# A change to a kernel

A Trainium2 kernel in raw Bass for eight cores. Each change is traced through the code before it is run; then its result is given, and at the end why.

## The inputs

From the reference program:

~~~python
D_MODEL = 2048
BATCH = 4
SEQ = 4096
DEPTH = 1
MIX_WIDTH = D_MODEL
HEAD_DIM = 128
ATTN_WIDTH = MIX_WIDTH // 2
ATTN_HEADS = ATTN_WIDTH // HEAD_DIM
POOL_WIDTH = MIX_WIDTH - ATTN_WIDTH
POOL_WINDOWS = (2, 4, 8, 16)
POOL_GROUPS = len(POOL_WINDOWS)
POOL_GROUP_WIDTH = POOL_WIDTH // POOL_GROUPS
IN_WIDTH = 3 * ATTN_WIDTH + POOL_WIDTH
MOBA_BLOCK = 256
MOBA_TOPK = 3
Q_CHUNK = 64
REL_BUCKETS = 32
REL_MAX_DIST = 1024
D_FF = 256 * ((8 * D_MODEL // 3 + 255) // 256)
CONV_WIDTH = 3
EPS = 1e-6
NEG = -1e30
def setup_inputs(seed: int = 0) -> dict:
    key = jax.random.key(seed)
    ks = jax.random.split(key, 16)
    f32 = jnp.float32
    nrm = lambda k, shape, s: jax.random.normal(k, shape, f32) * s
    return {
        'x': nrm(ks[0], (BATCH, SEQ, D_MODEL), 1.0),
        'attn_norm_g': 1.0 + nrm(ks[1], (DEPTH, D_MODEL), 0.02),
        'w_in': nrm(ks[2], (DEPTH, D_MODEL, IN_WIDTH), D_MODEL ** -0.5),
        'q_norm_g': 1.0 + nrm(ks[3], (DEPTH, HEAD_DIM), 0.02),
        'k_norm_g': 1.0 + nrm(ks[4], (DEPTH, HEAD_DIM), 0.02),
        'rel_bias': nrm(ks[5], (ATTN_HEADS, REL_BUCKETS), 0.5),
        'pool_w': nrm(ks[6], (DEPTH, POOL_GROUPS, POOL_GROUP_WIDTH, POOL_GROUP_WIDTH), POOL_GROUP_WIDTH ** -0.5),
        'pool_scale': 1.0 + nrm(ks[7], (DEPTH, POOL_WIDTH), 0.1),
        'w_out': nrm(ks[8], (DEPTH, MIX_WIDTH, D_MODEL), MIX_WIDTH ** -0.5),
        'ffn_norm_g': 1.0 + nrm(ks[9], (DEPTH, D_MODEL), 0.02),
        'w_up': nrm(ks[10], (DEPTH, D_MODEL, 2 * D_FF), D_MODEL ** -0.5),
        'conv_w': nrm(ks[11], (DEPTH, CONV_WIDTH, 2 * D_FF), CONV_WIDTH ** -0.5),
        'conv_b': nrm(ks[12], (DEPTH, 2 * D_FF), 0.01),
        'w_down': nrm(ks[13], (DEPTH, D_FF, D_MODEL), D_FF ** -0.5),
    }
~~~

## The kernel

This version passes the check below. Parts that the changes do not touch are left out, as marked.

~~~python
import math
import numpy as np
import concourse.bass as bass
import concourse.mybir as mybir
from contextlib import ExitStack
from concourse.bass_utils import run_bass_kernel_spmd
F32 = mybir.dt.float32
BF16 = mybir.dt.bfloat16
AF = mybir.ActivationFunctionType
ALU = mybir.AluOpType
AX = mybir.AxisListType
D = 2048
S = 4096
HD = 128
NH = 8
DFF = 5632
NJ = DFF // 128
EPS = 1e-6
BIG = 32768.0
NWIN = 4
HALO = 17
HW = HALO + 512
SEG = 514
NQT = 17
QTW = NQT * 128
NQ = 4 * 512 + 8
NSEG = 2
GW = 512
GU = NSEG * SEG
CH = 343
GC = 3 * CH
RC = (2, 516)
STRIP = 1920
NKH = 28
def WS(s):
    return 512 + 1024 * s
def build_program():
    nc = bass.Bass("TRN2", target_bir_lowering=False)
    pe, act, dve, pool, sp = nc.tensor, nc.scalar, nc.vector, nc.gpsimd, nc.sync
    def din(name, shape, dt=F32):
        return nc.dram_tensor(name, list(shape), dt, kind="ExternalInput").ap()
# ... lines 42 to 56 left out
    strip_d = din("strip", [NH, 128, STRIP])
# ... lines 58 to 63 left out
    out_d = nc.dram_tensor("out", [16, 128, 2048], F32, kind="ExternalOutput").ap()
    kT_s = nc.dram_tensor("kT_s", [NH, 128, S], BF16, kind="Internal").ap()
    qT_s = nc.dram_tensor("qT_s", [NH, 128, NQ], BF16, kind="Internal").ap()
    v_s = nc.dram_tensor("v_s", [NH, 128, 32, 128], BF16, kind="Internal").ap()
    strip_s = nc.dram_tensor("strip_s", [NH, 128, STRIP], BF16, kind="Internal").ap()
    mk_s = nc.dram_tensor("mk_s", [NH, 4, 16, 512], BF16, kind="Internal").ap()
    mkh_s = nc.dram_tensor("mkh_s", [NH, 16, 8], BF16, kind="Internal").ap()
    mT_s = nc.dram_tensor("mT_s", [6, 128, 8, CH], BF16, kind="Internal").ap()
    x1_s = nc.dram_tensor("x1_s", [24, 128, 4, CH], F32, kind="Internal").ap()
    hn2_s = nc.dram_tensor("hn2_s", [12, 128, 4, CH], BF16, kind="Internal").ap()
    top = ExitStack()
    uid = [0]
    def sb(name, shape, dt, stack=top):
        uid[0] += 1
        return stack.enter_context(nc.sbuf_tensor("sb%d_%s" % (uid[0], name), list(shape), dt))
    def sem(name, stack=top):
        return stack.enter_context(nc.semaphore(name))
    pp = [top.enter_context(nc.psum_tensor("pp%d" % i, [128, 1024], F32)) for i in range(4)]
    ppb = [p.bitcast(BF16) for p in pp]
    ps = [pp[b // 2][:, 512 * (b % 2):512 * (b % 2) + 512] for b in range(8)]
    ps7b = ppb[3][:, 1024:2048]
    ones_b = sb("ones_b", [128, 128], BF16)
# ... lines 86 to 97 left out
    nb31 = sb("nb31", [128, 8], F32)
    base = (nc.sbuf_base + 31) // 32 * 32
    def at(name, shape, dt, off):
        return nc.alloc_sbuf_tensor_at(name, list(shape), dt, offset=base + off)
# ... lines 102 to 119 left out
    def load_constants():
        sp.dma_start(out=gqk[:], in_=gqk_d).then_inc(d_cs, 16)
        sp.dma_start(out=pscale[:], in_=pscale_d).then_inc(d_cs, 16)
        sp.dma_start(out=bias31[:], in_=bias31_d).then_inc(d_cs, 16)
        sp.dma_start(out=flag[:], in_=flag_d).then_inc(d_cs, 16)
        sp.dma_start(out=g2T[:], in_=g2T_d).then_inc(d_cs, 16)
        sp.dma_start(out=cw[:], in_=cw_d).then_inc(d_cs, 16)
        sp.dma_start(out=cb[:], in_=cb_d).then_inc(d_cs, 16)
    dve.memset(ones_b[:], 1.0).then_inc(s_one, 1)
    dve.memset(epsc[:], EPS).then_inc(s_one, 1)
    dve.memset(zcol[:], 0.0).then_inc(s_one, 1)
    s_stage = sem("s_stage")
    nstage = [0]
    def stage_end():
        nstage[0] += 1
        for e in (pe, act, dve, pool, sp):
            e.drain().then_inc(s_stage, 1)
        for e in (pe, act, dve, pool, sp):
            e.wait_ge(s_stage, 5 * nstage[0])
    def stage1():
        hnO = at("hnO", [128, 16, NWIN * HW], BF16, 0)
        W = [at("W%d" % i, [128, 4, 16, 128], BF16, 67712 + 16384 * i) for i in range(4)]
# ... lines 142 to 148 left out
        sqx = [at("sqx%d" % i, [128, 4, 256], BF16, 199808 + 2048 * i) for i in range(2)]
# ... lines 150 to 168 left out
        poolw_b = at("poolw_b", [128, 4, 2, 256], BF16, 178048)
        d_x = [sem("d_x%d" % i) for i in range(8)]
        d_w = [sem("d_w%d" % i) for i in range(16)]
        d_stg = [sem("d_stg%d" % i) for i in range(3)]
        d_vst = [sem("d_vst%d" % i) for i in range(2)]
        d_mst = [sem("d_mst%d" % i) for i in range(2)]
        raw = at("raw", [128, 480], F32, 206720)
        sx = at("sx", [128, 480], BF16, 208640)
        d_bl, d_bs = sem("d_bl"), sem("d_bs")
        s_bs = sem("s_bs")
        d_late, d_pw = sem("d_late"), sem("d_pw")
        s_sx = sem("s_sx")
        s_ss = sem("s_ss")
        s_rx = sem("s_rx")
        s_hn = sem("s_hn")
        s_cp = sem("s_cp")
        s_mm = sem("s_mm")
        s_evd = sem("s_evd")
        s_eva = sem("s_eva")
# ... lines 188 to 205 left out
        extra = {}
        def after(U, st):
            extra.setdefault(U, []).append(st)
        def plan_norm(c, t_sq, t_rs, t_hn):
            for a in range(2):
                i = 2 * c + a
                for p in range(4):
                    after(t_sq[a][p], ("sq", i, p))
                    after(t_sq[a][p] + 1, ("ss", i, p))
                after(t_rs[a], ("rs", i))
                for p in range(4):
                    after(t_hn[a][p], ("hn", i, p))
                if i + 2 < 16:
                    after(t_hn[a][3], ("x", i + 2))
            if c % 2 == 0:
                after(t_hn[1][3], ("cp", c // 2))
        plan_norm(1, ((2, 2, 3, 3), (4, 4, 5, 5)), (4, 6), ((4, 4, 5, 5), (6, 6, 7, 7)))
        plan_norm(2, (range(18, 22), range(22, 26)), (22, 26), ((24, 24, 25, 25), (27, 28, 29, 30)))
        for c in range(3, 8):
            B = 32 + 16 * (c - 3)
            plan_norm(c, (range(B + 1, B + 5), range(B + 5, B + 9)), (B + 5, B + 9),
                      (range(B + 6, B + 10), range(B + 10, B + 14)))
        steps += [("x", 0), ("x", 1), ("w", 0)]
        for a in range(2):
            for p in range(4):
                steps += [("sq", a, p), ("ss", a, p)]
            steps.append(("rs", a))
            steps += [("hn", a, p) for p in range(4)] + [("x", 2 + a)]
        steps += [("w", 1), ("cp", 0), ("w", 2), ("w", 3)]
        for j in range(32):
            after(16 + 3 * j, ("bl", j))
            after(18 + 3 * j, ("bs", j))
        u = 0
        last_u = {}
        pend = None
        def flush():
            if pend is not None:
                steps.append(pend)
# ... lines 244 to 315 left out
        NA = n_a
        n_d = 0
        dve_at = {}
        for st in steps:
# ... lines 320 to 322 left out
        def unit_read(e, v):
            if ev[v][0] == "d":
                e.wait_ge(s_evd, dve_at[v])
            else:
                e.wait_ge(s_eva, ev[v][1])
        def hn_of(c):
            return hnX[:, :, :] if c % 2 == 0 else hnO[:, :, HW * (c // 2) + HALO:HW * (c // 2) + HW]
        def prog_sp():
            for st in steps:
# ... lines 332 to 354 left out
                        sp.dma_start(out=v_s[4 * si:4 * si + 4, :, 4 * c:4 * c + 4, :].rearrange("h p t d -> p h (t d)"),
                                     in_=vst[vn % 2][:].rearrange("p h t d -> p h (t d)")).then_inc(d_vst[vn % 2], 16)
                elif st[0] == "bl":
                    j = st[1]
                    if j:
                        sp.wait_ge(s_bs, j)
                    sp.dma_start(out=raw[:], in_=strip_d[j // 4, :, 480 * (j % 4):480 * (j % 4) + 480]).then_inc(d_bl, 16)
                elif st[0] == "bs":
                    j = st[1]
                    sp.wait_ge(s_bs, j + 1)
                    sp.dma_start(out=strip_s[j // 4, :, 480 * (j % 4):480 * (j % 4) + 480], in_=sx[:]).then_inc(d_bs, 16)
                elif st[0] == "late":
                    sp.wait_ge(s_mm, last_u[6, 3] + 1)
                    sp.wait_ge(s_cp, 4)
                    sp.dma_start(out=gmask[:], in_=gmask_d).then_inc(d_late, 16)
                    sp.dma_start(out=own[:], in_=own_d).then_inc(d_late, 16)
                    sp.dma_start(out=corr[:], in_=corr_d).then_inc(d_late, 16)
# ... lines 372 to 378 left out
                elif st[0] == "ready":
# ... lines 380 to 384 left out
                        sp.wait_ge(d_mst[i], 192)
                        sp.wait_ge(d_vst[i], 128)
                    sp.wait_ge(d_qs[0], 16)
                    sp.dma_start(out=kTh[0][:], in_=kT_s[0]).then_inc(d_k[0], 16)
                    sp.dma_start(out=vh[0][:, :, 0:128], in_=v_s[0]).then_inc(d_v[0], 16)
                    sp.dma_start(out=qTh[0][:], in_=qT_s[0]).then_inc(d_q[0], 16)
                    sp.wait_ge(d_bs, 512)
                    sp.dma_start(out=strip[0][:], in_=strip_s[0]).then_inc(d_st[0], 16)
                elif st[0] == "mask":
                    h = st[1]
                    sp.wait_ge(s_mc, h + 1)
                    sp.dma_start(out=mk_s[h].rearrange("(a s) n q -> (s n q) a", a=2).rearrange("(p q) a -> p a q", q=128),
                                 in_=mkT[h % 2][:]).then_inc(d_mk[h % 2], 16)
                    sp.dma_start(out=mkh_s[h], in_=mkh[h % 2][0:16, :]).then_inc(d_mk[h % 2], 16)
        def prog_pool():
            pool.dma_start(out=ident_b[:], in_=ident_d).then_inc(d_cp, 16)
            for st in steps:
                if st[0] == "w":
                    x = st[1]
                    if x == 0:
                        pool.wait_ge(d_x[7], 16)
                    elif x == 2:
                        pool.wait_ge(d_x[7], 32)
                    elif x >= 4:
                        pool.wait_ge(s_mm, last_u[7, x - 4] + 1)
                    for a in range(4):
                        src = w_v[x - 2, :, 4 * a:4 * a + 4, :] if x in (2, 3) else w_kpq[x if x < 2 else x - 2, :, a, :, :]
                        dst = Wv[x - 2][:, 4 * a:4 * a + 4, :] if x in (2, 3) else W[x % 4][:, a, :, :]
                        pool.dma_start(out=dst, in_=src).then_inc(d_w[4 * (x % 4) + a], 16)
                elif st[0] == "cp":
                    s = st[1]
                    pool.wait_ge(s_hn, 8 * (2 * s + 1))
                    pool.tensor_copy(out=hnO[:, :, HW * s:HW * s + HALO], in_=hnX[:, :, 512 - HALO:512]).then_inc(s_cp, 1)
                elif st[0] == "late":
                    pool.wait_ge(s_hn, 64)
                    pool.dma_start(out=poolw_b[:], in_=pool_w.rearrange("g (kh p) c -> p g kh c", p=128)).then_inc(d_pw, 16)
        def prog_pe():
            pe.wait_ge(s_one, 3)
            for st in steps:
                if st[0] == "ss":
                    _, i, p = st
                    pe.wait_ge(s_sx, 4 * i + p + 1)
                    if p == 0 and i >= 2:
                        pe.wait_ge(s_rx, 2 * (i - 2) + 1)
                    for b in range(4):
                        ins = pe.matmul(ps[6][:, 256 * (i % 2):256 * (i % 2) + 256], ones_b[:], sqx[p % 2][:, b, :],
                                        start=(p == 0 and b == 0), stop=(p == 3 and b == 3))
                    ins.then_inc(s_ss, 1)
                elif st[0] in ("k", "v", "p", "q"):
                    u = st[1]
                    if u >= 4:
                        unit_read(pe, u - 4)
                    bank = u % 4
# ... lines 438 to 487 left out
                elif st[0] == "qk":
# ... lines 489 to 491 left out
                    if kq >= 2:
                        pe.wait_ge(s_rd, kq - 1)
                    pe.matmul(ps[4 + kq % 2][:, 0:w], ones_b[:], sqb[kq % 2][:, 0:w], start=True, stop=True).then_inc(s_rot, 1)
                elif st[0] == "gate":
                    h = st[1]
# ... lines 497 to 514 left out
        for st in steps:
            if st[0] == "qk" and st[4] == 12:
                q_done[st[3]] = dve_at[st[1]]
        def prog_act():
            act.wait_ge(s_one, 3)
            for st in steps:
                if st[0] == "sq":
# ... lines 522 to 524 left out
                    if k >= 2:
                        act.wait_ge(s_ss, k - 1)
                    act.activation(out=sqx[p % 2][:], in_=xr[i % 2][:, 4 * p:4 * p + 4, :], func=AF.Square).then_inc(s_sx, 1)
                elif st[0] == "rs":
                    i = st[1]
# ... lines 530 to 532 left out
                    act.activation(out=xrs[i % 2][:], in_=ps[6][:, 256 * (i % 2):256 * (i % 2) + 256], func=AF.Ln,
                                   bias=epsc[:], scale=1.0 / D).then_inc(s_rx, 1)
                    act.wait_ge(s_rx, 2 * i + 1)
                    act.activation(out=xrs[i % 2][:], in_=xrs[i % 2][:], func=AF.Exp, bias=zcol[:], scale=-0.5
                                   ).then_inc(s_rx, 1)
                elif st[0] in ("k", "q"):
                    u, kq = st[1:3]
                    w = 8 if st[0] == "q" and st[4] == 4 else 512
                    act.wait_ge(s_mm, u + 1)
                    if kq >= 2:
                        act.wait_ge(s_rot, kq - 1)
                    act.activation(out=sqb[kq % 2][:, 0:w], in_=ps[u % 4][:, 0:w], func=AF.Square).then_inc(s_sq, 1)
                elif st[0] == "qk":
                    _, u, kq, h, c, _ = st
# ... lines 547 to 550 left out
                    act.activation(out=rr[kq % 2][:, 0:w], in_=ps[4 + kq % 2][:, 0:w], func=AF.Ln, bias=epsc[:],
                                   scale=1.0 / HD).then_inc(s_rd, 1)
                    act.wait_ge(s_rd, kq + 1)
                    act.activation(out=rr[kq % 2][:, 0:w], in_=rr[kq % 2][:, 0:w], func=AF.Exp, bias=zcol[:],
                                   scale=-0.5).then_inc(s_rr, 1)
                elif st[0] == "p":
                    _, u, t, n, na = st
# ... lines 558 to 561 left out
                    if n < 2:
                        act.activation(out=pT[t % 2][:, n, HALO:HW], in_=ps[u % 4][:], func=AF.Copy).then_inc(s_eva, 1)
                    else:
                        act.activation(out=pT[t % 2][:, :, 0:HALO],
                                       in_=ps[u % 4][:, 0:2 * HALO].rearrange("p (s c) -> p s c", s=2),
                                       func=AF.Copy).then_inc(s_eva, 1)
                elif st[0] == "po":
                    _, u, gi, n, na = st
# ... lines 570 to 574 left out
                    act.activation(out=mst[k % 2][:, half, :], in_=ps[u % 4][:, 0:CH], func=AF.Identity, bias=zcol[:],
                                   scale=pscale[:, 2 * g + half:2 * g + half + 1]).then_inc(s_eva, 1)
                elif st[0] == "mask":
                    h = st[1]
# ... lines 579 to 581 left out
                    act.activation(out=mkT[h % 2][:].rearrange("p a q -> p (a q)"), in_=ps7b[:, 544:800], func=AF.Copy)
                    act.activation(out=mkh[h % 2][0:16, :], in_=ps7b[0:16, 800:808], func=AF.Copy).then_inc(s_mc, 1)
                elif st[0] == "bs":
                    j = st[1]
                    act.wait_ge(d_bl, 16 * (j + 1))
                    if j == 0:
                        act.wait_ge(s_gqs, 2)
                    else:
                        act.wait_ge(d_bs, 16 * j)
                    act.activation(out=sx[:], in_=raw[:], func=AF.Exp, bias=nb31[:, j // 4:j // 4 + 1], scale=1.0
                                   ).then_inc(s_bs, 1)
        u_of_kq = {kq: u for u, kq in kq_of_u.items()}
        def prog_dve():
            def scales():
                dve.wait_ge(d_cs, 112)
                dve.tensor_scalar(out=gqs[:], in0=gqk[:, 0:1], scalar1=float(HD ** -0.5), scalar2=None,
                                  op0=ALU.mult).then_inc(s_gqs, 1)
                dve.tensor_scalar(out=nb31[:], in0=bias31[:], scalar1=-1.0, scalar2=None, op0=ALU.mult).then_inc(s_gqs, 1)
                dve.wait_ge(s_gqs, 2)
            dve.wait_ge(d_g1, 16)
            n_pd = 0
            for st in steps:
                if st[0] == "hn":
                    _, i, p = st
                    c, t0 = i // 2, 256 * (i % 2)
                    dve.wait_ge(s_rx, 2 * i + 2)
                    if c % 2 == 0 and c and i % 2 == 0 and p == 0:
                        dve.wait_ge(s_mm, last_u[c - 2, 3] + 1)
# ... lines 610 to 617 left out
                elif st[0] == "qk":
# ... lines 619 to 622 left out
                    if c < 8:
# ... lines 624 to 629 left out
                        dve.tensor_reduce(out=kmf[:, h, 2 * c:2 * c + 2], in_=stg[kq % 3][:].rearrange("p (n k) -> p n k", n=2),
                                          axis=AX.X, op=ALU.add).then_inc(s_km, 1)
                    else:
                        n = c - 8
# ... lines 634 to 712 left out
        for st in steps:
# ... lines 714 to 720 left out
    def stage2():
# ... lines 722 to 731 left out
        PT = [at("PT%d" % i, [128, 1024], BF16, 199808 + 2048 * i) for i in range(4)]
# ... lines 733 to 765 left out
        NP = len(pairs)
        first_pair[NH] = NP
        def width(m):
            _, s, n, tiles, _ = pairs[m]
            return tiles[1][1] + 512 - tiles[1][2]
# ... lines 771 to 776 left out
        ring = []
        def use(kind, k):
            ring.append((kind, k))
            return len(ring) - 1
        r_of = {}
        def scores_ahead(m):
            while len(r_of) < min(m + 4, NP):
                if len(ring) >= 3:
                    kind, k = ring[-3]
                    ready = {"ex": k, "hx": first_pair[min(k, NH - 1)] + 30, "hc": first_pair[min(k, NH - 1)] + 35, "tc": last_of.get(k, 0) + 4}[kind]
                    if ready > m:
                        return
                j = len(r_of)
                r_of[j] = use("ex", j)
                steps.append(("sc", j, r_of[j]))
# ... lines 792 to 824 left out
        for st in steps:
# ... lines 826 to 832 left out
        for st in steps:
# ... lines 834 to 839 left out
        def ring_free(r):
            if r < 3:
                return
            kind, k = ring[r - 3]
            if kind == "ex":
                pe.wait_ge(s_ex, ex_at[k])
            elif kind == "hx":
                pe.wait_ge(s_ex, hx_at[k])
            elif kind == "tc":
                pe.wait_ge(s_tc, k + 1)
            else:
                pe.wait_ge(s_hc, 2 * k + 2)
        def col(s):
            return GC * (s // 2) + SEG * (s % 2)
        def load_rows(h, s):
            n = 4 * s + 3
            sp.wait_ge(d_mk[h % 2], 32 * (h // 2 + 1))
            sp.dma_start(out=mrow[s][:].rearrange("p n q -> p (n q)"),
                         in_=mk_s[h, s, 0:n, :].rearrange("n q -> (n q)").unsqueeze(0).to_broadcast([128, 512 * n])
                         ).then_inc(d_mr[s], 16)
        def halves(t):
            return t[:].rearrange("p (a q) -> p a q", a=2)
        def near_bias(h, x0):
            a = strip[h % 2][:, x0:x0 + 512]
            return bass.AP(a.tensor, a.offset, [a.ap[0], [128, 2], [1, 512]])
# ... lines 865 to 904 left out
        def prog_pool():
            for st in steps:
                if st[0] == "wo" and st[1] < 16:
                    cc = st[1]
                    pool.wait_ge(s_pv, st[2])
                    pool.dma_start(out=wo_sb[:, cc, :], in_=w_out_v[:, cc, :]).then_inc(d_wo, 16)
        def prog_pe():
            pe.wait_ge(s_vz, 6)
            for st in steps:
                if st[0] == "sc":
                    _, m, r = st
                    h, s, n, tiles, near = pairs[m]
                    i = h % 2
                    if m == first_pair[h]:
                        pe.wait_ge(d_k[i], 16 * (h // 2 + 1))
                        pe.wait_ge(d_q[i], 16 * (h // 2 + 1))
                    ring_free(r)
                    for kt, o, q0 in tiles:
                        ins = pe.matmul(pp[r % 3][:, o:o + 512 - q0], kTh[i][:, 128 * kt:128 * kt + 128],
                                        qTh[i][:, 512 * s + q0:512 * s + 512], start=True, stop=True)
                    ins.then_inc(s_sc, 1)
                elif st[0] == "un":
                    m = st[1]
                    h, s, n, tiles, near = pairs[m]
                    i, f = h % 2, 4 * h + s
                    if m == first_pair[h]:
                        pe.wait_ge(d_v[i], 16 * (h // 2 + 1))
                    pe.wait_ge(s_dv, dv_end[m])
                    for a, (kt, o, q0) in enumerate(tiles):
                        for t in range(q0 // 128, 4):
                            first = m in slot_first and a == 0 and t % 2 == 0
                            if first and f:
                                pe.wait_ge(s_nr, 3 * f - 1 + t // 2)
                            last = a == 1 and (t == 1 and m in bank6_end or t == 3 and m in slot_end)
                            ins = pe.matmul(acc[:, t // 2, t % 2, :], PT[m % 4][:, o + 128 * t - q0:o + 128 * t - q0 + 128],
                                            vh[i][:, kt, 0:129], start=first, stop=last)
                    ins.then_inc(s_pv, 1)
                elif st[0] == "tp":
                    _, f, r = st
                    pe.wait_ge(s_nr, 3 * f + 3)
                    ring_free(r)
                    for t in range(4):
                        ins = pe.transpose(ppb[r % 3][:, 128 * t:128 * t + 128], on[f % 2][:, t, :], ident_b[:])
                    ins.then_inc(s_tp, 1)
                elif st[0] == "hq":
                    _, h, r = st
                    i = h % 2
                    ring_free(r)
                    for kt in range(NKH):
                        ins = pe.matmul(pp[r % 3][:, 8 * kt:8 * kt + 8], kTh[i][:, 128 * kt:128 * kt + 128],
                                        qTh[i][:, 2048:2056], start=True, stop=True)
                    ins.then_inc(s_sc, 1)
                elif st[0] == "hv":
                    _, h, r = st
                    i = h % 2
                    ring_free(r)
                    pe.wait_ge(s_hd, 5 * h + 5)
                    for kt in range(NKH):
                        pe.matmul(pp[r % 3][:, 0:8], vh[i][:, kt, 0:128], PTh[i][:, 8 * kt:8 * kt + 8],
                                  start=(kt == 0), stop=(kt == NKH - 1))
                    pe.matmul(pp[r % 3][:, 512:520], ones_b[:], hsb[:], start=True, stop=True).then_inc(s_hv, 1)
# ... lines 966 to 993 left out
        def prog_dve():
# ... lines 995 to 1000 left out
            for st in steps:
                if st[0] == "un":
                    m = st[1]
                    h, s, n, tiles, near = pairs[m]
                    P = PT[m % 4]
# ... lines 1006 to 1050 left out
                elif st[0] == "hx":
                    h = st[1]
                    i = h % 2
                    P = PTh[i]
# ... lines 1055 to 1086 left out
    def tail():
        gT = at("gT", [128, NJ, 1024], BF16, 0)
        sg = [at("sg%d" % i, [128, NSEG, GW], F32, 90112 + 4096 * i) for i in range(2)]
        H = at("H", [128, 16, GC], BF16, 109952)
# ... lines 1091 to 1093 left out
        cur = [o]
        def ring(name, n, shape, dt):
            size = up32(int(np.prod(shape[1:])) * (4 if dt is F32 else 2))
            tiles = [at("%s%d" % (name, i), shape, dt, cur[0] + size * i) for i in range(n)]
            cur[0] += size * n
            return tiles
# ... lines 1100 to 1104 left out
        rt = ring("rt", 4, [128, GC], F32)
        x1_v = x1_s.rearrange("(g n q) p b c -> g n q p b c", g=2, n=3)
        cur[0] = o
        x1r = ring("x1r", 5, [128, 4, CH], F32)
        xt = ring("xt", 3, [128, 2, CH], F32)
        spl = ring("spl", 2, [128, 4, CH], BF16)
        sq = ring("sq", 3, [128, CH], BF16)
        rs2 = ring("rs2", 2, [128, CH], F32)
        ln2 = ring("ln2", 1, [128, CH], F32)[0]
        d_xt = [sem("d_xt%d" % i) for i in range(3)]
        d_x1 = [sem("d_x1%d" % i) for i in range(5)]
        d_sp = [sem("d_sp%d" % i) for i in range(2)]
        s_om = sem("s_om")
        s_x1 = sem("s_x1")
        s_sq2 = sem("s_sq2")
        s_st2 = sem("s_st2")
        s_rs = sem("s_rs")
        s_h2 = sem("s_h2")
        s_fl = sem("s_fl")
        d_H = sem("d_H")
        d_wu = [sem("d_wu%d" % i) for i in range(2)]
        d_wd = [sem("d_wd%d" % i) for i in range(2)]
# ... lines 1127 to 1135 left out
        NU3 = 96
# ... lines 1137 to 1140 left out
        def load_wu(x):
            if x >= 2:
                pool.wait_ge(s_um, 6 * (x - 1))
            pool.dma_start(out=wub[x % 2][:], in_=w_up[x % NJ]).then_inc(d_wu[x % 2], 16)
        def load_wd(y):
            if y >= 2:
                pool.wait_ge(s_dm, 2 * (y - 1))
            pool.dma_start(out=wdb[y % 2][:], in_=w_down[y % 16]).then_inc(d_wd[y % 2], 16)
        def prog_pool():
            load_wu(0)
            load_wu(1)
            for u in range(NU3):
                if u % 4 == 3:
                    k = u // 4
                    pool.wait_ge(s_x1, u + 1)
                    pool.dma_start(out=x1_s[k], in_=x1r[k % 5][:]).then_inc(d_x1[k % 5], 16)
                for nn, q in norm_at.get(u, []):
                    if nn >= 3:
                        k = 4 * (nn - 3) + q
                        pool.wait_ge(s_h2, 16 * nn + 4 * q + 4)
                        pool.dma_start(out=hn2_s[k], in_=spl[k % 2][:]).then_inc(d_sp[k % 2], 16)
            for Gf in range(2):
                for j in range(NJ):
# ... lines 1164 to 1175 left out
        def prog_sp():
            def load_mT(n):
                sp.wait_ge(s_om, 16 * (n - 1))
                sp.dma_start(out=mTb[n % 2][:], in_=mT_s[n]).then_inc(d_mT[n % 2], 16)
            def load_xt(p):
                if p >= 3:
                    sp.wait_ge(s_x1, 2 * (p - 2))
                sp.dma_start(out=xt[p % 3][:], in_=xto[p]).then_inc(d_xt[p % 3], 16)
# ... lines 1184 to 1195 left out
            for Gf in range(2):
                def load_rt(v):
                    g, m = v // 16, v % 16
                    if v >= 4:
                        sp.wait_ge(d_o[v % 4], 16 * (v // 4))
                    sp.dma_start(out=rt[v % 4][:].rearrange("p (n c) -> p n c", n=3),
                                 in_=x1_v[g, :, m // 4, :, m % 4, :].rearrange("n p c -> p n c")
                                 ).then_inc(d_rt[v % 4], 16)
                if Gf == 0:
                    sp.wait_ge(s_um, 6 * NJ)
                    for k in range(12):
                        n, q = k // 4, k % 4
                        sp.dma_start(out=H[:, 4 * q:4 * q + 4, CH * n:CH * n + CH], in_=hn2_s[k]).then_inc(d_H, 16)
                sp.wait_ge(s_cv, 5 * NJ * (Gf + 1))
                for v in range(16 * Gf, 16 * Gf + 3):
# ... lines 1211 to 1214 left out
                    sp.wait_ge(s_da, 2 * v + 2)
                    sp.dma_start(out=out_d[v % 16, :, 1024 * Gf:1024 * Gf + 1024].rearrange("p (s t) -> p s t", s=NSEG),
                                 in_=win(rt[v % 4], 2)).then_inc(d_o[v % 4], 16)
            for i in range(4):
                sp.wait_ge(d_o[i], 128)
        def prog_pe():
            def sums(u):
                pe.wait_ge(s_sq2, u + 1)
                if u % 16 == 0 and u >= 32:
                    pe.wait_ge(s_rs, 2 * (u // 16 - 2) + 1)
                pe.matmul(ps[6 + (u // 16) % 2][:, 0:CH], ones_b[:], sq[u % 3][:], start=(u % 16 == 0),
                          stop=(u % 16 == 15)).then_inc(s_st2, 1)
            pe.wait_ge(d_wo, 256)
            for u in range(NU3):
                n, do = u // 16, u % 16
                a0 = CH * n
                if do == 0:
                    pe.wait_ge(d_mT[n % 2], 16 * (n // 2 + 1))
                if u >= 6:
                    pe.wait_ge(s_x1, u - 5)
                for cc in range(16):
                    src = aT[:, cc, a0:a0 + CH] if cc < 8 else mTb[n % 2][:, cc - 8, :]
                    ins = pe.matmul(ps[u % 6][:, 0:CH], wo_sb[:, cc, do * 128:(do + 1) * 128], src,
                                    start=(cc == 0), stop=(cc == 15))
                ins.then_inc(s_om, 1)
                if u >= 2:
                    sums(u - 2)
            sums(NU3 - 2)
            sums(NU3 - 1)
            pe.wait_ge(s_fl, 1)
            pe.wait_ge(s_x1, NU3)
            pe.wait_ge(s_rs, 12)
            for Gf in range(2):
                if Gf:
                    pe.wait_ge(d_H, 192)
                for j in range(NJ):
                    x = NJ * Gf + j
                    pe.wait_ge(d_wu[x % 2], 16 * (x // 2 + 1))
                    for b in range(6):
                        gv, c = b // 3, b % 3
                        if x >= 1:
                            pe.wait_ge(s_y0, 6 * (x - 1) + b + 1)
                        for dc in range(16):
                            ins = pe.matmul(ps[b][:, 0:CH], wub[x % 2][:, gv, dc, :], H[:, dc, CH * c:CH * c + CH],
                                            start=(dc == 0), stop=(dc == 15))
                        ins.then_inc(s_um, 1)
                for v in range(32 * Gf, 32 * Gf + 32):
                    y, c = v // 2, v % 2
                    pe.wait_ge(d_wd[y % 2], 16 * (y // 2 + 1))
                    if v >= 2:
                        pe.wait_ge(s_da, v - 1)
                    for j in range(NJ):
                        if v == 32 * Gf and j >= 38:
                            pe.wait_ge(s_cv, 5 * (NJ * Gf + j + 1))
                        elif v == 32 * Gf and j == 0:
                            pe.wait_ge(s_cv, 5 * (NJ * Gf + 38))
                        ins = pe.matmul(ps[6 + v % 2][:], wdb[y % 2][:, j, :], gT[:, j, 512 * c:512 * c + 512],
                                        start=(j == 0), stop=(j == NJ - 1))
                    ins.then_inc(s_dm, 1)
        def prog_act():
            for u in range(NU3):
                n = u // 16
                act.wait_ge(s_x1, u + 1)
                if u >= 3:
                    act.wait_ge(s_st2, u - 2)
                act.activation(out=sq[u % 3][:], in_=x1r[(u // 4) % 5][:, u % 4, :], func=AF.Square).then_inc(s_sq2, 1)
                if u % 16 == 3 and n or u == NU3 - 1:
                    for nn in ([n - 1] if u % 16 == 3 else [n]):
                        act.wait_ge(s_st2, 16 * nn + 16)
                        act.activation(out=ln2[:], in_=ps[6 + nn % 2][:, 0:CH], func=AF.Ln, bias=epsc[:],
                                       scale=1.0 / D).then_inc(s_rs, 1)
                        act.wait_ge(s_rs, 2 * nn + 1)
                        if nn >= 2:
                            act.wait_ge(s_h2, 16 * (nn - 1))
                        act.activation(out=rs2[nn % 2][:], in_=ln2[:], func=AF.Exp, bias=zcol[:],
                                       scale=-0.5).then_inc(s_rs, 1)
            act.wait_ge(s_h2, 96)
            for i in range(2):
# ... lines 1293 to 1295 left out
            for x in range(2 * NJ):
                j, i = x % NJ, x % 2
                for b in range(6):
# ... lines 1299 to 1305 left out
                    act.activation(out=yb[i][gv][:, CH * c:CH * c + CH], in_=ps[b][:, 0:CH], func=AF.Identity,
                                   bias=cb[:, jj:jj + 1], scale=cw[:, 2, jj:jj + 1]).then_inc(s_y0, 1)
                act.wait_ge(s_cv, 5 * x + 2)
                if x == NJ or x == NJ + 1:
                    for k in range(4):
                        act.wait_ge(d_o[k], 64)
                act.activation(out=sg[i][:], in_=win(yb[i][0], 2), func=AF.Silu).then_inc(s_sg, 1)
        def win(t, first):
            return t[:, 0:GU].rearrange("p (s c) -> p s c", s=NSEG)[:, :, first:first + GW]
        def prog_dve():
            for u in range(NU3):
                n, do, k = u // 16, u % 16, u // 4
                dve.wait_ge(d_xt[(u // 2) % 3], 16 * (u // 6 + 1))
                dve.wait_ge(s_om, u + 1)
                if k >= 5:
                    dve.wait_ge(d_x1[k % 5], 16 * (k // 5))
                    dve.wait_ge(s_h2, 4 * (k - 4))
                dve.tensor_tensor(out=x1r[k % 5][:, u % 4, :], in0=ps[u % 6][:, 0:CH], in1=xt[(u // 2) % 3][:, u % 2, :],
                                  op=ALU.add).then_inc(s_x1, 1)
                for nn, q in norm_at.get(u, []):
                    dve.wait_ge(s_rs, 2 * nn + 2)
                    if nn >= 3 and 4 * (nn - 3) + q >= 2:
                        kk = 4 * (nn - 3) + q
                        dve.wait_ge(d_sp[kk % 2], 16 * (kk // 2))
                    for b in range(4):
                        d = 4 * q + b
                        if nn < 3:
                            dst = H[:, d, CH * nn:CH * nn + CH]
                        else:
                            dst = spl[(4 * (nn - 3) + q) % 2][:, b, :]
                        dve.scalar_tensor_tensor(out=dst, in0=x1r[(4 * nn + q) % 5][:, b, :], scalar=g2T[:, d:d + 1],
                                                 in1=rs2[nn % 2][:], op0=ALU.mult, op1=ALU.mult).then_inc(s_h2, 1)
                    if (nn, q) == (2, 3):
                        dve.wait_ge(s_h2, 48)
                        dve.tensor_scalar(out=H[:, :, 0:2], in0=H[:, :, 0:2], scalar1=flag[:], scalar2=None,
                                          op0=ALU.mult).then_inc(s_fl, 1)
            for Gf in range(2):
                for j in range(NJ):
                    x = NJ * Gf + j
                    i = x % 2
                    for gv in range(2):
                        jj = NJ * gv + j
                        u, y = ub[i][gv], yb[i][gv]
                        dve.wait_ge(s_y0, 6 * x + 3 * gv + 3)
                        dve.scalar_tensor_tensor(out=win(y, 2), in0=win(u, 1), scalar=cw[:, 1, jj:jj + 1], in1=win(y, 2),
                                                 op0=ALU.mult, op1=ALU.add).then_inc(s_cv, 1)
                        dve.wait_ge(s_cv, 5 * x + 2 * gv + 1)
                        dve.scalar_tensor_tensor(out=win(y, 2), in0=win(u, 0), scalar=cw[:, 0, jj:jj + 1], in1=win(y, 2),
                                                 op0=ALU.mult, op1=ALU.add).then_inc(s_cv, 1)
                    dve.wait_ge(s_sg, x + 1)
                    dve.wait_ge(s_cv, 5 * x + 4)
                    dve.tensor_tensor(out=gT[:, j, :].rearrange("p (s t) -> p s t", s=NSEG), in0=sg[i][:],
                                      in1=win(yb[i][1], 2), op=ALU.mult).then_inc(s_cv, 1)
                for v in range(32 * Gf, 32 * Gf + 32):
                    y, c0 = v // 2, RC[v % 2]
                    dve.wait_ge(d_rt[y % 4], 16 * (y // 4 + 1))
                    dve.wait_ge(s_dm, v + 1)
                    dve.tensor_tensor(out=rt[y % 4][:, c0:c0 + 512], in0=ps[6 + v % 2][:], in1=rt[y % 4][:, c0:c0 + 512],
                                      op=ALU.add).then_inc(s_da, 1)
        prog_pool()
        prog_sp()
# ... lines 1367 to 1376 left out
def _rel_bucket_np(n):
    n = np.maximum(n, 0)
    max_exact = 16
    nf = np.maximum(n, max_exact).astype(np.float32)
    large = max_exact + (np.log(nf / np.float32(max_exact)) / np.float32(math.log(1024 / max_exact))
                         * np.float32(32 - max_exact)).astype(np.int32)
    large = np.minimum(large, 31)
    return np.where(n < max_exact, n, large)
# ... lines 1385 to 1403 left out
    def stat(c0):
        return w_in[:, c0:c0 + 512].reshape(16, 128, 4, 128).transpose(1, 2, 0, 3)
    def mov(c0):
        return w_in[:, c0:c0 + 512].reshape(16, 128, 512).transpose(1, 0, 2)
# ... lines 1408 to 1427 left out
    for core in range(8):
# ... lines 1429 to 1448 left out
def unpack_core(o, full, core):
    b, r = core // 2, core % 2
    got = np.asarray(o).reshape(D, 4, 512).transpose(1, 2, 0)
    want = full[b].reshape(4, 2, 512, D)[:, r]
    return got, want
_NC_CACHE = {}
def kernel(**inputs):
    maps = _prep_inputs(inputs)
    if "nc" not in _NC_CACHE:
        _NC_CACHE["nc"] = build_program()
    nc = _NC_CACHE["nc"]
    res = run_bass_kernel_spmd(nc, maps, core_ids=list(range(8)))
    out = np.empty((4, S, D), np.float32)
    for core in range(8):
        got, want = unpack_core(res.results[core]["out"], out, core)
        want[:] = got
    return out
~~~

## The check

Each version is built for the chip and then run in the instruction-level simulator with its race detector on. The run must end, and the outputs must be finite and agree with the reference within bounds. A version can fail by a data race, a semaphore race, a deadlock, NaN or inf, wrong values, a read of memory that it has not written, or a refusal by the build. The simulator fills memory that was never written with NaN and refuses most reads of bytes that still belong to an earlier tile.

## Change 1, to the kernel above

~~~diff
--- before.py
+++ after.py
@@ -172,12 +172,14 @@
         d_stg = [sem("d_stg%d" % i) for i in range(3)]
         d_vst = [sem("d_vst%d" % i) for i in range(2)]
         d_mst = [sem("d_mst%d" % i) for i in range(2)]
-        raw = at("raw", [128, 480], F32, 206720)
-        sx = at("sx", [128, 480], BF16, 208640)
+        raw = at("raw", [128, 384], F32, 206720)
+        sx = at("sx", [128, 384], BF16, 208256)
+        sqf = at("sqf", [128, 256], F32, 209024)
         d_bl, d_bs = sem("d_bl"), sem("d_bs")
         s_bs = sem("s_bs")
         d_late, d_pw = sem("d_late"), sem("d_pw")
         s_sx = sem("s_sx")
+        s_sp = sem("s_sp")
         s_ss = sem("s_ss")
         s_rx = sem("s_rx")
         s_hn = sem("s_hn")
@@ -211,7 +213,11 @@
                 i = 2 * c + a
                 for p in range(4):
                     after(t_sq[a][p], ("sq", i, p))
-                    after(t_sq[a][p] + 1, ("ss", i, p))
+                    if i < 4:
+                        after(t_sq[a][p] + 1, ("ss", i, p))
+                    else:
+                        after(t_sq[a][p], ("sp", i, p))
+                        after(t_sq[a][p] + 2, ("ss", i, p))
                 after(t_rs[a], ("rs", i))
                 for p in range(4):
                     after(t_hn[a][p], ("hn", i, p))
@@ -220,11 +226,11 @@
             if c % 2 == 0:
                 after(t_hn[1][3], ("cp", c // 2))
         plan_norm(1, ((2, 2, 3, 3), (4, 4, 5, 5)), (4, 6), ((4, 4, 5, 5), (6, 6, 7, 7)))
-        plan_norm(2, (range(18, 22), range(22, 26)), (22, 26), ((24, 24, 25, 25), (27, 28, 29, 30)))
+        plan_norm(2, (range(18, 22), range(22, 26)), (23, 27), ((24, 25, 26, 26), (28, 28, 29, 30)))
         for c in range(3, 8):
             B = 32 + 16 * (c - 3)
-            plan_norm(c, (range(B + 1, B + 5), range(B + 5, B + 9)), (B + 5, B + 9),
-                      (range(B + 6, B + 10), range(B + 10, B + 14)))
+            plan_norm(c, (range(B + 1, B + 5), range(B + 5, B + 9)), (B + 6, B + 10),
+                      (range(B + 7, B + 11), range(B + 11, B + 15)))
         steps += [("x", 0), ("x", 1), ("w", 0)]
         for a in range(2):
             for p in range(4):
@@ -232,9 +238,9 @@
             steps.append(("rs", a))
             steps += [("hn", a, p) for p in range(4)] + [("x", 2 + a)]
         steps += [("w", 1), ("cp", 0), ("w", 2), ("w", 3)]
-        for j in range(32):
-            after(16 + 3 * j, ("bl", j))
-            after(18 + 3 * j, ("bs", j))
+        for j in range(40):
+            after(8 + 3 * j, ("bl", j))
+            after(10 + 3 * j, ("bs", j))
         u = 0
         last_u = {}
         pend = None
@@ -358,11 +364,11 @@
                     j = st[1]
                     if j:
                         sp.wait_ge(s_bs, j)
-                    sp.dma_start(out=raw[:], in_=strip_d[j // 4, :, 480 * (j % 4):480 * (j % 4) + 480]).then_inc(d_bl, 16)
+                    sp.dma_start(out=raw[:], in_=strip_d[j // 5, :, 384 * (j % 5):384 * (j % 5) + 384]).then_inc(d_bl, 16)
                 elif st[0] == "bs":
                     j = st[1]
                     sp.wait_ge(s_bs, j + 1)
-                    sp.dma_start(out=strip_s[j // 4, :, 480 * (j % 4):480 * (j % 4) + 480], in_=sx[:]).then_inc(d_bs, 16)
+                    sp.dma_start(out=strip_s[j // 5, :, 384 * (j % 5):384 * (j % 5) + 384], in_=sx[:]).then_inc(d_bs, 16)
                 elif st[0] == "late":
                     sp.wait_ge(s_mm, last_u[6, 3] + 1)
                     sp.wait_ge(s_cp, 4)
@@ -388,7 +394,7 @@
                     sp.dma_start(out=kTh[0][:], in_=kT_s[0]).then_inc(d_k[0], 16)
                     sp.dma_start(out=vh[0][:, :, 0:128], in_=v_s[0]).then_inc(d_v[0], 16)
                     sp.dma_start(out=qTh[0][:], in_=qT_s[0]).then_inc(d_q[0], 16)
-                    sp.wait_ge(d_bs, 512)
+                    sp.wait_ge(d_bs, 640)
                     sp.dma_start(out=strip[0][:], in_=strip_s[0]).then_inc(d_st[0], 16)
                 elif st[0] == "mask":
                     h = st[1]
@@ -415,6 +421,17 @@
                     s = st[1]
                     pool.wait_ge(s_hn, 8 * (2 * s + 1))
                     pool.tensor_copy(out=hnO[:, :, HW * s:HW * s + HALO], in_=hnX[:, :, 512 - HALO:512]).then_inc(s_cp, 1)
+                elif st[0] == "sp":
+                    _, i, p = st
+                    k = 4 * (i - 4) + p
+                    pool.wait_ge(s_sx, 4 * i + p + 1)
+                    if k:
+                        pool.wait_ge(s_sp, 3 * k)
+                    pool.tensor_tensor(out=sqf[:], in0=sqx[p % 2][:, 0, :], in1=sqx[p % 2][:, 1, :], op=ALU.add).then_inc(s_sp, 1)
+                    pool.wait_ge(s_sp, 3 * k + 1)
+                    pool.tensor_tensor(out=sqf[:], in0=sqf[:], in1=sqx[p % 2][:, 2, :], op=ALU.add).then_inc(s_sp, 1)
+                    pool.wait_ge(s_sp, 3 * k + 2)
+                    pool.tensor_tensor(out=sqx[p % 2][:, 0, :], in0=sqf[:], in1=sqx[p % 2][:, 3, :], op=ALU.add).then_inc(s_sp, 1)
                 elif st[0] == "late":
                     pool.wait_ge(s_hn, 64)
                     pool.dma_start(out=poolw_b[:], in_=pool_w.rearrange("g (kh p) c -> p g kh c", p=128)).then_inc(d_pw, 16)
@@ -423,12 +440,16 @@
             for st in steps:
                 if st[0] == "ss":
                     _, i, p = st
-                    pe.wait_ge(s_sx, 4 * i + p + 1)
+                    if i < 4:
+                        pe.wait_ge(s_sx, 4 * i + p + 1)
+                    else:
+                        pe.wait_ge(s_sp, 3 * (4 * (i - 4) + p) + 3)
                     if p == 0 and i >= 2:
                         pe.wait_ge(s_rx, 2 * (i - 2) + 1)
-                    for b in range(4):
+                    nb = 4 if i < 4 else 1
+                    for b in range(nb):
                         ins = pe.matmul(ps[6][:, 256 * (i % 2):256 * (i % 2) + 256], ones_b[:], sqx[p % 2][:, b, :],
-                                        start=(p == 0 and b == 0), stop=(p == 3 and b == 3))
+                                        start=(p == 0 and b == 0), stop=(p == 3 and b == nb - 1))
                     ins.then_inc(s_ss, 1)
                 elif st[0] in ("k", "v", "p", "q"):
                     u = st[1]
@@ -588,7 +609,7 @@
                         act.wait_ge(s_gqs, 2)
                     else:
                         act.wait_ge(d_bs, 16 * j)
-                    act.activation(out=sx[:], in_=raw[:], func=AF.Exp, bias=nb31[:, j // 4:j // 4 + 1], scale=1.0
+                    act.activation(out=sx[:], in_=raw[:], func=AF.Exp, bias=nb31[:, j // 5:j // 5 + 1], scale=1.0
                                    ).then_inc(s_bs, 1)
         u_of_kq = {kq: u for u, kq in kq_of_u.items()}
         def prog_dve():
@@ -1108,7 +1129,8 @@
         x1r = ring("x1r", 5, [128, 4, CH], F32)
         xt = ring("xt", 3, [128, 2, CH], F32)
         spl = ring("spl", 2, [128, 4, CH], BF16)
-        sq = ring("sq", 3, [128, CH], BF16)
+        sq = ring("sq", 6, [128, CH], BF16)
+        sqf2 = ring("sqf2", 1, [128, CH], F32)[0]
         rs2 = ring("rs2", 2, [128, CH], F32)
         ln2 = ring("ln2", 1, [128, CH], F32)[0]
         d_xt = [sem("d_xt%d" % i) for i in range(3)]
@@ -1117,6 +1139,7 @@
         s_om = sem("s_om")
         s_x1 = sem("s_x1")
         s_sq2 = sem("s_sq2")
+        s_sf = sem("s_sf")
         s_st2 = sem("s_st2")
         s_rs = sem("s_rs")
         s_h2 = sem("s_h2")
@@ -1150,6 +1173,14 @@
             load_wu(0)
             load_wu(1)
             for u in range(NU3):
+                if u < NU3 - 4 and u % 4:
+                    f = 3 * (u // 4) + u % 4 - 1
+                    pool.wait_ge(s_sq2, u + 1)
+                    if f:
+                        pool.wait_ge(s_sf, f)
+                    pool.tensor_tensor(out=sq[u % 6][:] if u % 4 == 3 else sqf2[:],
+                                       in0=sq[(u - 1) % 6][:] if u % 4 == 1 else sqf2[:], in1=sq[u % 6][:],
+                                       op=ALU.add).then_inc(s_sf, 1)
                 if u % 4 == 3:
                     k = u // 4
                     pool.wait_ge(s_x1, u + 1)
@@ -1218,12 +1249,16 @@
             for i in range(4):
                 sp.wait_ge(d_o[i], 128)
         def prog_pe():
-            def sums(u):
-                pe.wait_ge(s_sq2, u + 1)
-                if u % 16 == 0 and u >= 32:
-                    pe.wait_ge(s_rs, 2 * (u // 16 - 2) + 1)
-                pe.matmul(ps[6 + (u // 16) % 2][:, 0:CH], ones_b[:], sq[u % 3][:], start=(u % 16 == 0),
-                          stop=(u % 16 == 15)).then_inc(s_st2, 1)
+            def sums(u, k):
+                n = k // 4
+                if k == 23:
+                    pe.wait_ge(s_sq2, u + 1)
+                else:
+                    pe.wait_ge(s_sf, 3 * k + 3)
+                if k % 4 == 0 and n >= 2:
+                    pe.wait_ge(s_rs, 2 * (n - 2) + 1)
+                pe.matmul(ps[6 + n % 2][:, 0:CH], ones_b[:], sq[u % 6][:], start=(k % 4 == 0),
+                          stop=(k % 4 == 3 if k < 23 else u == NU3 - 1)).then_inc(s_st2, 1)
             pe.wait_ge(d_wo, 256)
             for u in range(NU3):
                 n, do = u // 16, u % 16
@@ -1237,10 +1272,11 @@
                     ins = pe.matmul(ps[u % 6][:, 0:CH], wo_sb[:, cc, do * 128:(do + 1) * 128], src,
                                     start=(cc == 0), stop=(cc == 15))
                 ins.then_inc(s_om, 1)
-                if u >= 2:
-                    sums(u - 2)
-            sums(NU3 - 2)
-            sums(NU3 - 1)
+                if u >= 6 and u % 4 == 2:
+                    sums(u - 3, (u - 6) // 4)
+                if u == NU3 - 1:
+                    for v in range(NU3 - 4, NU3):
+                        sums(v, 23)
             pe.wait_ge(s_fl, 1)
             pe.wait_ge(s_x1, NU3)
             pe.wait_ge(s_rs, 12)
@@ -1275,12 +1311,15 @@
             for u in range(NU3):
                 n = u // 16
                 act.wait_ge(s_x1, u + 1)
-                if u >= 3:
-                    act.wait_ge(s_st2, u - 2)
-                act.activation(out=sq[u % 3][:], in_=x1r[(u // 4) % 5][:, u % 4, :], func=AF.Square).then_inc(s_sq2, 1)
+                if u >= 6:
+                    if (u - 6) % 4 < 3:
+                        act.wait_ge(s_sf, 3 * ((u - 6) // 4) + max((u - 6) % 4, 1))
+                    else:
+                        act.wait_ge(s_st2, (u - 6) // 4 + 1)
+                act.activation(out=sq[u % 6][:], in_=x1r[(u // 4) % 5][:, u % 4, :], func=AF.Square).then_inc(s_sq2, 1)
                 if u % 16 == 3 and n or u == NU3 - 1:
                     for nn in ([n - 1] if u % 16 == 3 else [n]):
-                        act.wait_ge(s_st2, 16 * nn + 16)
+                        act.wait_ge(s_st2, 4 * nn + 4 if nn < 5 else 27)
                         act.activation(out=ln2[:], in_=ps[6 + nn % 2][:, 0:CH], func=AF.Ln, bias=epsc[:],
                                        scale=1.0 / D).then_inc(s_rs, 1)
                         act.wait_ge(s_rs, 2 * nn + 1)
~~~

### Trace

**Step 1. The diff in order.**
- Stage 1 memory: `raw`, `sx` narrow to 384 columns, `sqf` is new, semaphore `s_sp` is new.
- `plan_norm`: for `i >= 4` a step `sp` is added, `ss` moves to t+2; the `rs` and `hn` times shift.
- Strip copy: 40 pieces of 384, from U=8; `d_bs` total 640; `j // 5` in SP and ACT.
- Pool `sp`: three adds through `sqf` into `sqx[p % 2][:, 0, :]`.
- PE `ss`: one matmul instead of four for `i >= 4`, waiting on `s_sp`.
- Tail: `sq` ring 3 to 6, `sqf2`, `s_sf`; Pool adds groups of four; PE sums per group; ACT waits change.

**Step 2. Stage 1 addresses.** `raw` is 384*4 = 1536 B, 206720 to 208256. `sx` is 768 B, to 209024. `sqf` is 1024 B, to 210048. The three abut without overlap. The old end was 209600, so the end grows by 448 B. The Trainium skill's SBUF page gives about 208 KiB usable, 212992 B, leaving 2944 B for `base`. The visible constants (`ones_b` 256, `cw` 3*88*4 = 1056, `cb` 352, the identity 256, small columns) come to roughly 2.2 KiB, but lines 86 to 97 are left out, so the sum stays open, with no overflow shown.

**Step 3. Strip pieces.** 5*384 = 1920 = `STRIP`; j = 39 gives head 7, columns 1536 to 1920. 40*16 = 640 matches `sp.wait_ge(d_bs, 640)`. `nb31[:, j // 5...]` uses the same head. SP `bl` j waits `s_bs >= j`, so `raw` is free; ACT `bs` j waits `d_bl >= 16(j+1)` and `d_bs >= 16j`, so the load landed and `sx` is free. With one piece in flight per semaphore, full counts are unambiguous.

**Step 4. Can the earlier or later steps hang?** The first `bs` is now at U=10 and needs `s_gqs` 2 from `scales()`, whose call is left out. The last `bs` is at U=127. From c = 2 on, chunk c begins at unit 16c, so eight chunks give units 0 to 127, and the `p` and `q` units follow. U=127 therefore exists, and `ready`, which waits for 640, needs the later `q` results. No printed line puts `scales()` after U=10; this is a residual only.

**Step 5. Step order of the norms.** For c=2, a=0: `sq` and `sp` at 18 to 21, `ss` at 20 to 23, `rs` at 23. Insertion puts `ss(4,3)` into `extra[23]` before `rs(4)`. For a=1: `ss` at 24 to 27, `rs` at 27, `hn` to 30, before chunk 2 at 32. For c=3, B=32: `ss` 35 to 38, `rs` 38, a=1 `ss` 39 to 42, `rs` 42, `hn` 43 to 46, before 48. For c=7, B=96: `hn` ends at 110, before 112. Each chunk finishes in time.

**Step 6. Does `sq` wait on a later `ss`?** `sq(4,2)` has k=18 and waits `s_ss` 17, that is `ss(4,0)` at U=20. That entry was inserted at p=0, before `sq(4,2)` at p=2. `sq(5,0)` at 22 needs `ss(4,2)` at 22, inserted in the earlier loop. At B+5 the same relation holds. `ss` waits on `sp`, which stands two units earlier, and `sp` on `sq` just before it. All these waits point backwards, so they add no cycle. Pool's `cp` waits `s_hn` 24 for s=1, at U=30, after `sp(5,3)` at 25 and before `sp(6,0)` at 33.

**Step 7. Hazards on `sqx` and `sqf`.** For i=4, p=0, k=0: Pool waits `s_sx >= 17`, adds, waits 1, adds, waits 2, writes block 0. PE waits `s_sp >= 3`. For k=1 the first add waits 3, so `sqf` has been read. Last: i=15, p=3, k=47, PE waits 144. The GPSIMD page of the Trainium skill says consecutive Pool instructions are no barrier; here each dependent pair has a semaphore wait. ACT overwrites `sqx[p % 2]` only after `s_ss >= k-1`, which follows PE and thus Pool. All four blocks are written by ACT before the adds. Operands are SBUF, legal for Pool.

**Step 8. PSUM group for `i >= 4`.** `start` at p=0, b=0; `stop` at p=3, b=0 since nb=1. The sum over partitions through `ones_b` of four pre-added blocks equals the old four matmuls, with one bf16 rounding. `s_ss` still rises once per (i,p). The two halves of `ps[6]` still alternate, and the group for i ends before the one for i+1 starts, so `start` clears no live sum.

**Step 9. Tail Pool adds.** u=1, f=0: `sqf2 = sq[0]+sq[1]`, after `s_sq2 >= 2`. u=2, f=1 waits `s_sf` 1. u=3, f=2 writes `sq[3]`. u=5, f=3 waits 3 before rewriting `sqf2`. Last group k=22: u=91, f=68, writes `sq[1]`. Units 92 to 95 are skipped by `u < NU3 - 4`.

**Step 10. Tail PE counts.** u=6 calls `sums(3, 0)`, u=66 calls `sums(63, 15)`, u=94 calls `sums(91, 22)`. k=22 waits `s_sf >= 69`, the full total. At u=95 four sums with k=23 follow; n=5, start False, stop at 95. `s_st2` totals 23+4 = 27, matching ACT's wait; nn=4 waits 20, as k=16 to 19 give.

**Step 11. Slot reuse.** ACT at u=6 waits `s_sf` 1 (unit 0 read at f=0); u=7 also 1; u=8 waits 2; u=9 waits `s_st2` 1. u=93: v=87, `s_st2 >= 22`, from `sums(87, 21)` at PE u=90. u=95: v=89, `s_sf >= 67`, f=66 done. Every overwritten slot has its last reader waited on.

**Step 12. Tail deadlock.** DVE unit 20 needs norm 0's first block, hence ACT at u=19, `s_st2 >= 4`, PE u=18, `s_sf` 12, Pool u=15. Pool reaches u=15 with only `s_sq2` and `s_x1` waits and `s_sf` waits on its own earlier adds. For nn=3, ACT u=67 needs PE u=66, `s_sf` 48, Pool u=63, before Pool blocks on `s_h2` for nn=3. For nn=5, the direct sums need only squares, so Pool waiting at the end is not in that chain. No cycle appears.

**Step 13. Tail space and overlay.** Growth is 3*704 + 1376 = 3488 B. The second ring set sums to 27520+8256+5504+4224+1376+2752+1376 = 51008 B above `o`, whose lines are left out. If `wub` (16384 B) follows H (142880), the end is 210272 plus `base`, near but below 212992 with about 2.2 KiB of constants. Any later overwrite of this ring set comes only after norms end: ACT waits `s_h2` 96, and Pool's store of nn=5, q=3 waits the same.

**Step 14. Forecast.** No traced count or hazard breaks. The riskiest new access is ACT's overwrite of a six-slot `sq`, closed by the `s_sf` and `s_st2` waits of step 11. The residual risks are the space totals and the unseen place of `scales()`. A pass is expected.

Verdict before the run: it passes the check (chance of passing: 77 in 100).

### Result

The version failed with a data race.

~~~text
PsumBankConflict: PSUM bank conflict (core 0): Activation READ(pp3) and the earlier PE WRITE(pp3) both use PSUM bank 6, partitions 0-31, and nothing orders them: the earlier instruction is PE instruction #485 and engine Activation is only synchronized with PE instructions through #468.
Prior Instruction I-1646 :  PE Matmult out=[dt.float32@pp3_set+256:[[1024, 128], [1, 256]]] in=[dt.bfloat16@sqx0_78_set:[[1024, 128], [1, 256]], dt.bfloat16@sb1_ones_b_set:[[128, 128], [1, 128]]] start_tensor_calc=True stop_tensor_calc=False tile_size=(128, 128) tile_position=(0, 0)  update:S[s_ss]++1
Current Instruction I-6436 : ACT Activation out=[dt.float32@xrs0_80_set:[[256, 128], [1, 256]]] in=[dt.float32@pp3_set:[[1024, 128], [1, 256]], dt.float32@sb4_epsc_set:[[1, 128], [1, 1]], 0.00048828125, 0] func=ActivationFunctionType.Ln  update:S[s_rx]++1
~~~

## Trying a fix

The message pairs ACT's `Ln` of an even `i`, reading columns 0 to 255 of `ps[6]`, with PE's first `ss` matmul of `i + 1`, writing columns 256 to 511 of the same bank 6. Before the change `rs` of the even `i` stood ahead of `("sq", i + 1, 0)`, so the `s_sx` wait ordered PE behind the read. Now `plan_norm(2, ...)` puts that `sq` and `sp` at 22, `rs` at 23 and `ss` at 24; chunks 3 to 7 repeat this at B + 5, B + 6 and B + 7. PE waits for `s_sp` and for `s_rx` of `i - 2`, neither of which covers `rs` of `i - 1`. PE must wait for the previous `Ln`, count `2 * (i - 1) + 1`. That one wait serves every chunk and keeps the new schedule.

~~~diff
--- before.py
+++ after.py
@@ -446,5 +446,5 @@
                         pe.wait_ge(s_sp, 3 * (4 * (i - 4) + p) + 3)
                     if p == 0 and i >= 2:
-                        pe.wait_ge(s_rx, 2 * (i - 2) + 1)
+                        pe.wait_ge(s_rx, 2 * (i - 1) + 1)
                     nb = 4 if i < 4 else 1
                     for b in range(nb):
~~~

The `Ln` of `i - 1` raises `s_rx` to `2 * (i - 1) + 1`, so no later group can open in bank 6 before that read ends. Each such `rs` precedes `ss` in `steps`, also for i = 2 and 3, so the new wait points backwards and should close no cycle. No space or count changes. What remains is a fault that the first one hid, in the strip schedule or the tail; the tail's printed counts agree. Chance of passing: 86 in 100.

The patched version passed the check.

The run confirms that waiting for the previous `Ln` cures the conflict; the patched version was not run on a chip. All of change 1 stays. PE now starts the group of `i` only after the `Ln` of `i - 1` has ended, and its work behind the wait is held too. The guard `if p == 0 and i >= 2` leaves out i = 1, which `s_sx` already orders behind `rs` of 0. The waits of `rs` itself stand in left-out lines, so the absence of a deadlock rests on the run that passed.

## Why change 1 failed

The rule, from the Trainium skill's PSUM page, goes by bank and quadrant, so disjoint columns do not help. The old protection was indirect: PE's wait for the square relied on ACT having issued that square after the `Ln`. If the two accesses overlap in time on a chip, the page gives `PSUM_COLLISION` and mostly wrong reads; that was not run.

The trace in hindsight. Step 8 stopped too early. Its sentence is true of PE's own order: "The two halves of `ps[6]` still alternate, and the group for i ends before the one for i+1 starts". It compared PE only with PE and never placed ACT's `Ln` read of the same bank beside the next group's write.

Step 5 listed `rs` at 23 and the a=1 `ss` from 24 and concluded only that chunks finish in time. Position in `steps` orders one engine's own program, not PE against ACT. Step 6 had `sq(5,0)` at 22, so the reversal against `rs(4)` at 23 was already in the trace's numbers.

Step 14's "No traced count or hazard breaks" falls with this. So does its list of residual risks, which names only the space totals and the place of `scales()`, and its choice of the `sq` overwrite as the riskiest access. The recounted semaphore totals in steps 3, 7, 9, 10 and 11 hold. Step 13's total rests on an assumed position of `o`; the patched version's pass showed no second fault there.

To carry over. When a change moves the steps of two engines past each other, check that any two accesses by different engines to one PSUM bank and quadrant, whatever their columns, are still ordered one way or the other, directly or through a semaphore chain.
